# A change to a kernel

A Trainium2 kernel in raw Bass. Each change is traced through the code before it is run; then its result is given, and at the end why.

## The inputs

From the reference program:

~~~python
D_MODEL = 1024
BATCH = 1
SEQ = 512
DEPTH = 1
N_MIXERS = 4
MIX_WIDTH = 256
HEAD_DIM = 64
N_HEADS = 4
NORM_EPS = 1e-6
NEG_INF = -1e30
GDN_CONV = 4
GDN_CHUNK = 64
SG_CHUNK = 128
SG_GROUPS = 4
SG_GROUP_DIM = MIX_WIDTH // SG_GROUPS
RWKV_DECAY_RANK = 64
RWKV_A_RANK = 64
RWKV_GN_EPS = 64e-5
RW_WIDTH = 3 * MIX_WIDTH + RWKV_DECAY_RANK + RWKV_A_RANK
NSA_KV_DIM = HEAD_DIM
NSA_CMP_LEN = 32
NSA_CMP_STRIDE = 16
NSA_CMP_RATIO = NSA_CMP_LEN // NSA_CMP_STRIDE
NSA_CMP_HIDDEN = 64
NSA_SEL_BLOCK = 64
NSA_N_SEL = 8
NSA_FORCE_BONUS = 1e4
NSA_WINDOW = 256
NSA_Q_BLOCK = 128
NSA_SEL_Q_BLOCK = 64
IN_SPLITS = (
    3 * MIX_WIDTH,
    N_HEADS,
    N_HEADS,
    MIX_WIDTH,
    MIX_WIDTH,
    MIX_WIDTH,
    MIX_WIDTH,
    RW_WIDTH,
    MIX_WIDTH,
    MIX_WIDTH,
    6 * NSA_KV_DIM,
    3 * N_HEADS,
    MIX_WIDTH,
    N_MIXERS * D_MODEL,
)
IN_OFFSETS = tuple(sum(IN_SPLITS[: i + 1]) for i in range(len(IN_SPLITS) - 1))
D_IN = sum(IN_SPLITS)
DEPTH_2 = 2
def setup_inputs(seed=0):
    out = dict(first_inputs(seed))
    for name, value in second_inputs(seed + 1).items():
        if name != "x":
            out[name + "_2"] = value
    return out
def setup_inputs(seed=0):
    import zlib
    import numpy as np
    out = dict(_drawn_inputs(seed))
    spreads = {}
    factors = {'sg_ln_gain': 4.47,
     'sg_ln_bias': 8.0,
     'sg_b_s': 3.12,
     'rw_w_up': 5.35,
     'rw_a0': 5.534,
     'rw_k_k': 4.156,
     'rw_k_a': 4.079,
     'rw_gn_bias': 8.0,
     'nsa_cmp_pos': 6.628,
     'norm_mix_g_2': 8.0,
     'norm_mlp_g_2': 2.785,
     'qk_gain_a_2': 8.0,
     'lambda_a_2': 6.512,
     'subln_g_a_2': 8.0,
     'qk_gain_b_2': 8.0,
     'gate_bias_2': 8.0}
    for name, (base, spread) in spreads.items():
        noise = np.random.default_rng([zlib.crc32(name.encode()), seed]).standard_normal(out[name].shape)
        drawn = base * np.exp(spread * noise) if base else spread * noise
        out[name] = jnp.asarray(drawn.astype(out[name].dtype))
    for name, factor in factors.items():
        out[name] = (out[name] * factor).astype(out[name].dtype)
    return out
~~~

## The kernel

This version passes the check below. Parts that the changes do not touch are left out, as marked.

~~~python
import itertools
import math
import numpy as np
import concourse.bass as bass
import concourse.mybir as mybir
from concourse.alu_op_type import AluOpType as ALU
ACT = mybir.ActivationFunctionType
F32 = mybir.dt.float32
F32R = mybir.dt.float32r
I32 = mybir.dt.int32
AX_X = mybir.AxisListType.X
P = 128
T = 512
D = 1024
NT = T // P
ND = D // P
H = 4
E = 64
MIX = 256
EPS = 1e-6
# ... lines 21 to 27 left out
ROOTS_AT = ND * T + NT * 8 + 2 * NT * MIX + 6 * (T + 3) + 7 * (T + 1)
MASKS = 9 * P + 64
KINDS = ("gdn", "rwkv")
LN_AND_EXP = "natural_log_exp_and_others"
class Signal:
# ... lines 33 to 37 left out
    def one(self):
        self.count += 1
        return self.sem, 1
    def dma(self):
        self.count += 16
        return self.sem, 16
    def at(self, k):
        assert k > 0
        return self.sem, self.base + k
    def order_of(self, names):
        self.names = {n: j + 1 for j, n in enumerate(names)}
        assert len(self.names) == len(names)
    def step(self, name):
        assert self.names[name] == self.count - self.base + 1, (name, self.count - self.base)
        return self.one()
    def after(self, name):
        return self.sem, self.base + self.names[name]
    def all_of_stage(self, k):
        return self.sem, self.base + k
# ... lines 57 to 63 left out
def weight_plan(a):
    plan = []
    w = a["w_in"][0]
    for name, ranges in P1_CHUNKS.items():
        width, parts = p1_width(name), []
# ... lines 69 to 105 left out
class Weights:
    def __init__(self, nc, arrays):
        at = (nc.sbuf_base + 31) // 32 * 32
        self.ring = nc.alloc_sbuf_tensor("weight_ring", [P, RING, SLOT], F32)
# ... lines 110 to 118 left out
        def width(key):
# ... lines 120 to 124 left out
        self.before = [max([j for j in range(m) if self.hi_slot[j] == self.hi_slot[m]], default=None)
                       for m in range(len(self.in_parts))]
# ... lines 127 to 130 left out
        for n, (_, parts) in enumerate(self.plan):
            count[n % RING] += 16 * len(parts)
            self.need.append(count[n % RING])
    def take(self, pe, key, width):
        n = self.number[key]
        pe.wait_ge(self.landed[n % RING].sem, self.need[n])
        s = self.ring[:, n % RING, :]
        return s[:, 0:SLOT // width * width].rearrange("p (k c) -> p k c", c=width)
    def piece(self, q):
        m, j = q // PIECES_OF_CHUNK, q % PIECES_OF_CHUNK
        n, width = self.in_parts[m], self.widths[m]
        view = lambda s: s[:, 0:ND * width].rearrange("p (k c) -> p k c", c=width)
        rows = slice(j * ND // PIECES_OF_CHUNK, (j + 1) * ND // PIECES_OF_CHUNK)
        return n, m, [view(s)[:, rows, :] for s in (self.ring[:, n % RING, :], self.hi[self.hi_slot[m]][:],
                                                    self.lo[:, n % RING, :])]
    def split_hi(self, act):
        n, m, (w, hi, _) = self.piece(self.next_hi)
        if self.next_hi % PIECES_OF_CHUNK == 0:
            act.wait_ge(self.landed[n % RING].sem, self.need[n])
            if self.before[m] is not None:
                signal, value = self.released[self.in_parts[self.before[m]]]
                act.wait_ge(signal.sem, value)
        act.activation(hi, w, ACT.Copy).then_inc(self.hi_done, 1)
        self.next_hi += 1
    def split_lo(self, eng):
        n, m, (w, hi, lo) = self.piece(self.next_lo)
        eng.wait_ge(self.hi_done, self.next_lo + 1)
        eng.tensor_tensor(lo, w, hi.bitcast(F32), ALU.subtract).then_inc(self.lo_done, 1)
        self.next_lo += 1
# ... lines 160 to 164 left out
    def parts(self, key):
        n = self.number[key]
        m = self.in_parts.index(n)
        width = self.widths[m]
        view = lambda s: s[:, 0:ND * width].rearrange("p (k c) -> p k c", c=width)
        return view(self.hi[self.hi_slot[m]][:]), view(self.lo[:, n % RING, :])
    def wait_parts(self, pe, key, k):
        m = self.in_parts.index(self.number[key])
        if k % (ND // PIECES_OF_CHUNK) == 0:
            pe.wait_ge(self.lo_done, PIECES_OF_CHUNK * m + k * PIECES_OF_CHUNK // ND + 1)
    def release(self, signal):
        self.released.append((signal, signal.count))
    def feed(self, sp):
        limit = len(self.plan) if self.limit is None else self.limit
        while self.loaded < min(limit, len(self.released) + RING):
# ... lines 180 to 185 left out
            for view, offset, *among in self.plan[n][1]:
# ... lines 187 to 192 left out
                sp.dma_start(dst, view).then_inc(*self.landed[n % RING].dma())
            self.loaded += 1
PIECES_OF_CHUNK = 4
# ... lines 196 to 199 left out
PAR = {}
# ... lines 201 to 217 left out
class Squares:
    def __init__(self, kernel, gain=None):
        self.kernel, self.gain = kernel, gain
        place = lambda j, n: kernel.arena[:, SPLIT_AT - j * T:SPLIT_AT - (j - n) * T].rearrange("p (n t) -> p n t", t=T)
        self.rows = [place(4, 2)] + ([place(6, 2)] if gain else [])
        self.totals = [place(1, 1)[:, 0, :]] + ([place(2, 1)[:, 0, :]] if gain else [])
    def square(self, act, k, src):
        signals = self.kernel
        if k >= 2:
            act.wait_ge(*signals.squares_added.at(max(1, k - 2)))
        if self.gain:
            act.activation(self.rows[1][:, k % 2, :], src, ACT.Square, scale=self.gain(k)).then_inc(*signals.act_order.one())
        act.activation(self.rows[0][:, k % 2, :], src, ACT.Square).then_inc(*signals.row_squared.one())
    def add(self, dve, k):
        signals = self.kernel
        dve.wait_ge(*signals.row_squared.at(k + 1))
        if k >= 2:
            dve.wait_ge(*signals.squares_added.at(k - 1))
        for j in reversed(range(len(self.rows))):
            total = self.totals[j]
            ins = dve.tensor_tensor(total, self.rows[j][:, 0, :] if k == 1 else total, self.rows[j][:, k % 2, :], ALU.add)
            if j:
                ins.then_inc(*signals.dve_order.one())
        ins.then_inc(*signals.squares_added.one())
class Normalisation:
    def __init__(self, kernel, gain, shift, rs, dst, squares=None, first_mean=None):
# ... lines 244 to 250 stand in the diff
            ins = pe.matmul(k.bank[6 + j], k.ones[:], self.squares.totals[j], start=True, stop=True)
        ins.then_inc(*k.squares_summed.one())
    def mean(self, dve):
        k = self.kernel
        dve.wait_ge(*k.squares_summed.at(1))
        if self.first_mean is None:
            ins = dve.tensor_scalar(self.rs, k.bank[6], 1.0 / D, EPS, ALU.mult, ALU.add)
        else:
            dve.tensor_scalar(self.first_mean, k.bank[6], 1.0 / D, EPS, ALU.mult, ALU.add).then_inc(*k.mean_first.one())
            dve.wait_ge(*k.mean_first.at(1))
            ins = dve.scalar_tensor_tensor(self.rs, self.first_mean, EPS * D, k.bank[7], ALU.mult, ALU.add)
        ins.then_inc(*k.mean_done.one())
    def root(self, act):
        k = self.kernel
        act.wait_ge(*k.mean_done.at(1))
        act.activation(self.rs, self.rs, ACT.Ln, scale=1.0 if self.first_mean is None else 1.0 / D)\
           .then_inc(*k.log_done.one())
        act.wait_ge(*k.log_done.at(1))
        act.activation(self.rs, self.rs, ACT.Exp, scale=-0.5).then_inc(*k.root_done.one())
    def first_root(self, act):
        k, mean = self.kernel, self.first_mean
        act.activation(mean, mean, ACT.Ln).then_inc(*k.log_done.one())
# ... lines 273 to 279 stand in the diff
    def vector(self, dve):
        for k in range(ND):
            self.vector_row(dve, k)
    def vector_and_second(self, dve, second, behind=None):
        for k in range(ND + 2):
            if k < ND:
                self.vector_row(dve, k)
            if k >= 2:
                second(k - 2)
            if behind is not None:
                behind(k)
# ... lines 291 to 307 left out
class Modulation:
# ... lines 309 to 318 left out
        self.hi, self.ones = rounded[:, 1024:1536], rounded[:, 1536:1536 + P]
# ... lines 320 to 334 left out
    def load(self, eng):
        k, q = self.kernel, self.loads
        c, half = q // 2, q % 2
        if q >= 2:
            eng.wait_ge(*k.ada_used.at(q - 1))
        eng.dma_start(self.w[:, half], columns(self.source, 512 * c, 512, 4 * half, 4)).then_inc(*k.ada_landed[half].dma())
        self.loads += 1
# ... lines 342 to 359 left out
    def scalar(self, act, n):
        k = self.kernel
        if n == 0:
            act.activation(self.ones, k.ones[:], ACT.Copy).then_inc(*k.mod_ones.one())
# ... lines 364 to 391 left out
        for _ in range(self.steps(n)):
# ... lines 393 to 415 left out
        for j, (at, name) in enumerate(((8, "norm_mix_g_2"), (32, "norm_mlp_g_2"))):
# ... lines 417 to 420 left out
    def __init__(self, kernel, squares, by_class=False):
        self.kernel, self.squares = kernel, squares
# ... lines 423 to 436 left out
class Turns:
# ... lines 438 to 447 left out
    def load(self, eng):
# ... lines 449 to 474 left out
        seq = kernel.order(dve, kernel.dve_order)
# ... lines 476 to 521 left out
class Reach:
# ... lines 523 to 529 left out
    def take(self):
        kernel = self.kernel
        self.lam, self.lsum = kernel.take(2, 2, 2, E), kernel.take(4)
        self.place, self.above = kernel.take(1), kernel.take(3)
    def load(self, eng):
        kernel = self.kernel
        a, landed = kernel.a, kernel.params_landed
        for l in range(2):
            eng.dma_start(kernel.subln[:, l, :], a["subln_g_a_2"][l:l + 1].broadcast_to([P, P])).then_inc(*landed.dma())
            eng.dma_start(self.lam[:, l], a["lambda_a_2"][l:l + 1].rearrange("l a e -> l (a e)")
                          .broadcast_to([P, 4 * E])).then_inc(*landed.dma())
    def scalar(self, act):
        kernel = self.kernel
        act.wait_ge(*kernel.lam_summed.at(1))
        act.activation(self.lsum, self.lsum, ACT.Exp).then_inc(*kernel.lam_done.one())
# ... lines 545 to 553 left out
    def vector(self, dve):
        kernel = self.kernel
        LAM = [0.8 - 0.6 * math.exp(-0.3 * l) for l in range(2)]
        seq = kernel.order(dve, kernel.dve_order)
# ... lines 558 to 576 left out
        dve.wait_ge(*kernel.params_landed.all_of_stage(16 * 4))
# ... lines 578 to 602 left out
    def first_result(self, dve, k):
        kernel = self.kernel
        x, gain = kernel.xT[:, k, :], kernel.par[:, PAR["final_gain"] + k:PAR["final_gain"] + k + 1]
        dve.scalar_tensor_tensor(x, x, gain, kernel.first_roots, ALU.mult, ALU.mult).then_inc(*kernel.dve_order.one())
class Kernel:
    def __init__(self, nc, arrays, out):
        self.nc, self.a, self.out = nc, arrays, out
        Signal.everyone = []
        self.w = Weights(nc, arrays)
        self.banks = nc.alloc_psum_tensor("bank", [P, 8, 512], F32)
        self.bank = [self.banks[:, b, :] for b in range(8)]
        sb = self.sb
        self.xT = sb("xT", [P, ND, T])
        h_at = (nc.sbuf_base + 31) // 32 * 32
        self.hT = sb("hT", [P, ND, T])
        self.ident = sb("ident", [P, P])
        self.ones = sb("ones", [P, P])
        self.par = sb("par", [P, PAR_N])
        at = (nc.sbuf_base + 31) // 32 * 32
        self.arena = sb("arena", [P, ARENA])
# ... lines 623 to 629 left out
                        for j, p in enumerate(("hi", "lo"))]
        self.w.hi = [part(f"chunk_hi_{j}", [SLOT], at + 4 * (CHUNKS_AT + (1 - j) * SLOT)) for j in range(2)]
        self.first_hi = part("first_h_hi", [ND, T], at)
        self.w.hi += [part(f"first_chunk_hi_{j}", [SLOT], at + 4 * (ARENA - (2 - j) * SLOT)) for j in range(2)]
# ... lines 634 to 639 stand in the diff
        self.act_order = Signal(nc, "act_order")
        self.dve_order = Signal(nc, "dve_order")
        self.pool_order = Signal(nc, "pool_order")
        self.act_ready = Signal(nc, "act_ready")
        self.dve_ready = Signal(nc, "dve_ready")
# ... lines 645 to 651 left out
        self.row_squared, self.squares_added = Signal(nc, "row_squared"), Signal(nc, "squares_added")
# ... lines 653 to 678 left out
    def take(self, *dims):
        n = math.prod(dims)
        v = self.arena[:, self.top:self.top + n]
        self.top += n
        assert self.top <= ARENA, (self.top, ARENA)
        if len(dims) == 1:
            return v
        names = "abcd"[:len(dims)]
        return v.rearrange(f"p ({' '.join(names)}) -> p {' '.join(names)}",
                           **{names[j]: dims[j] for j in range(1, len(dims))})
    def end_stage(self, name):
        for s in Signal.everyone:
            s.base = s.count
        if name == STOP:
            with self.nc.Block() as block:
                @block.sync
                def _(sp):
                    for s in self.w.landed:
                        sp.wait_ge(*s.all())
            raise Stop
    def order(self, eng, signal):
        def seq(ins):
            ins.then_inc(*signal.one())
            eng.wait_ge(*signal.all())
        return seq
    def load(self):
        nc, a = self.nc, self.a
# ... lines 706 to 711 stand in the diff
                seq = self.order(pool, self.pool_order)
                pool.memset(self.ones[:], 1.0).then_inc(*self.pool_order.one())
                seq(pool.memset(self.ident[:], 0.0))
                pool.affine_select(out=self.ident[:], in_=self.ident[:], compare_op=ALU.not_equal, fill=1.0,
                                   base=0, pattern=[[-1, P]], channel_multiplier=1).then_inc(*self.pool_ready.one())
# ... lines 717 to 730 stand in the diff
                pe.transpose(self.bank[0][:, n:n + m], rows[0:m, 1, :],
                             self.ident[0:m, 0:m]).then_inc(*self.mm_done.one())
            @block.vector
            def _(dve):
# ... lines 735 to 740 stand in the diff
            def _(act):
                for name, n in PAR_ROWS:
                    c0 = PAR[name]
                    half, r = (0, c0) if c0 < PAR_SPLIT else (1, c0 - PAR_SPLIT)
                    v = a[name]
                    while len(v.shape) > 1:
# ... lines 747 to 804 stand in the diff
        self.after_ys = self.top
        self.ab = self.take(NT, 8)
        self.z_gdn = self.take(NT, MIX)
# ... lines 808 to 810 left out
        assert self.top == ROOTS_AT
# ... lines 812 to 821 left out
        mean, rstd = self.take(NT, H), self.take(NT, H)
        assert self.top <= ARENA - 2 * SLOT
        self.top = after_inputs
# ... lines 825 to 850 left out
        square = acc.rearrange("p a t -> p (a t)").rearrange("p (i c) -> p i c", i=NT)
        layer_dve, layer_act = self.att.mixed, self.att.copied
        layer_dve.order_of(["mean0", "mean", "centred", "sq", "var0", "var", "normed0", "normed1", "normed", "tables"])
        layer_act.order_of(["tanh", "root"])
        qkvT, rwT = self.qkvT, self.rwT
        convolved, shifted = {6 + c: c for c in range(6)}, {12 + c: c for c in range(7)}
        self.mixed_dve.order_of([("conv", c) for c in range(6)] + [("shift", c) for c in range(7)])
        self.mixed_act.order_of([("silu", c) for c in range(6)])
        NB = 8
        h, h_first, h_split, norm = (self.first_hi, self.split_h[1]), self.shifted, self.pool_ready, self.norm
# ... lines 861 to 873 left out
        by_act = list(itertools.accumulate(kind == "tokens" for _, kind, *_ in tiles))
        last = [t + 1 == len(tiles) or tiles[t + 1][0] != tiles[t][0] for t in range(len(tiles))]
        place = [sum(x[0] == tile[0] for x in tiles[:t]) for t, tile in enumerate(tiles)]
# ... lines 877 to 882 stand in the diff
                    if t >= NB:
                        if by_dve[t - NB]:
                            pe.wait_ge(*self.evac_dve.at(by_dve[t - NB]))
# ... lines 886 to 899 left out
                                                stop=k == ND - 1 and b_ == 1)
                    ins.then_inc(*self.mm_done.one())
                    if last[t]:
# ... lines 903 to 909 stand in the diff
                        self.w.split_hi(act)
                    if t - 2 in convolved:
                        c = convolved[t - 2]
# ... lines 913 to 915 left out
                    if (name, i) == ("zz", 1):
                        act.wait_ge(*self.mixed_dve.after(("shift", 6)))
                        act.activation(rwT[0:E, 6, 1:], rwT[0:E, 6, 1:], ACT.Tanh).then_inc(*layer_act.step("tanh"))
                        act.activation(self.cond, self.par[:, PAR["c_2"]:PAR["c_2"] + ND], ACT.Silu)\
                           .then_inc(*self.act_order.one())
                    if (name, i, kind) == ("ab", 1, "tokens"):
                        act.preload_act_table_set(LN_AND_EXP)
                        act.wait_ge(*layer_dve.after("var"))
                        act.activation(rstd, rstd, ACT.Ln).then_inc(*self.act_order.one())
                        act.wait_ge(*self.act_order.all())
                        act.activation(rstd, rstd, ACT.Exp, scale=-0.5).then_inc(*layer_act.step("root"))
                    if kind == "features":
                        continue
                    act.wait_ge(*self.mm_done.at(t + 1))
                    if name in ("ab", "keys"):
                        act.wait_ge(*self.evac_dve.at(by_dve[t]))
# ... lines 932 to 934 left out
                    elif name == "zz":
                        act.activation(self.sg[:, i, 512:], out[:, 0:MIX], ACT.Silu).then_inc(*self.act_order.one())
# ... lines 937 to 942 left out
                for t, (name, kind, i, lo, n) in enumerate(tiles):
                    if name == "keys" and kind == "tokens":
                        act.activation(self.ns[:, i, TM_NG:TM_NG + 12], self.bank[t % NB][:, E:E + 12], ACT.Sigmoid)\
                           .then_inc(*self.act_order.one())
            @block.vector
            def _(dve):
# ... lines 949 to 955 stand in the diff
                    dve.wait_ge(*self.evac_dve.at(c + 1))
                    if c >= 2:
                        dve.wait_ge(*self.mixed_act.after(("silu", c - 2)))
# ... lines 959 to 966 left out
                def shift(c):
                    dve.wait_ge(*self.pool_order.at(2))
                    dve.wait_ge(*self.evac_dve.at(8 + c + 1))
# ... lines 970 to 978 left out
                def normalise():
# ... lines 980 to 996 left out
                    dve.wait_ge(*layer_act.after("root"))
# ... lines 998 to 1017 left out
                for t, (name, kind, i, lo, n) in enumerate(tiles):
# ... lines 1019 to 1027 left out
                    if kind == "features":
                        dve.wait_ge(*self.mm_done.at(t + 1))
                        dve.tensor_copy(features[name][i], out[:]).then_inc(*self.evac_dve.one())
                    elif name == "ab":
                        dve.wait_ge(*self.mm_done.at(t + 1))
                        dve.tensor_copy(self.ab[:, i, :], out[:, 0:8]).then_inc(*self.dve_order.one())
                        dve.tensor_copy(self.ns[:, i, TM_VS:TM_VS + E], out[:, 8 + MIX:n]).then_inc(*self.evac_dve.one())
                    elif name == "keys":
                        dve.wait_ge(*self.mm_done.at(t + 1))
                        dve.tensor_copy(self.ns[:, i, TM_VW:TM_VW + E], out[:, 0:E]).then_inc(*self.evac_dve.one())
            @block.gpsimd
            def _(pool):
# ... lines 1040 to 1043 left out
                pool.wait_ge(*self.mm_done.at(28))
# ... lines 1045 to 1088 left out
    def attention(self, name, units, groups, parts=1, beside=None):
        nc = self.nc
        keep = self.top
# ... lines 1092 to 1111 left out
        with nc.Block() as block:
            @block.tensor
            def _(pe):
# ... lines 1115 to 1153 left out
                def sums(n, u):
# ... lines 1155 to 1228 left out
            def _(sp):
                self.w.feed(sp)
        self.top = keep
        self.end_stage(name)
    def preparations(self):
# ... lines 1234 to 1241 left out
        at = ARENA - MASKS
# ... lines 1243 to 1257 left out
        keep = self.top
# ... lines 1259 to 1279 left out
        with nc.Block() as block:
# ... lines 1281 to 1299 left out
            def _(pool):
                pool.wait_ge(*self.sg_landed.all())
                pool.affine_select(out=w_rows, in_=w_rows, compare_op=ALU.is_ge, fill=0.0, base=0,
                                   pattern=[[0, H], [-1, P]], channel_multiplier=1)\
                    .then_inc(*pool_done.step("w_rows"))
# ... lines 1305 to 1341 left out
            def _(dve):
# ... lines 1343 to 1379 left out
                for g in range(H):
                    dve.wait_ge(*mm.after(f"mixed{g // 2}"))
                    cols = slice(g * E, (g + 1) * E)
# ... lines 1383 to 1397 left out
        self.top = keep
        self.end_stage("preparations")
    def sparse_attention(self):
# ... lines 1401 to 1406 left out
        for i in range(NT):
            qs = [self.nsa_qT[half(h % 2), h // 2, i * P:(i + 1) * P] for h in range(H)]
            kinds = [(0, 0, None), (1, 0, TM_VS), (2, max(0, i - 2), TM_VW)]
            for kind, b0, vcol in kinds:
                g = len(groups)
                part_of[g] = q
                for h in range(H):
# ... lines 1414 to 1422 left out
                    units.append(dict(parts=[part], values=values, group=g,
                                      cols=(h * E, h * E + values[0].shape[-1])))
# ... lines 1425 to 1428 left out
                def take_out(dve, seq, bank, i=i, kind=kind, g=g):
                    q0 = part_of[g]
                    y = self.y_nsa[:, i, :].rearrange("p (h e) -> p h e", h=H)
                    sums = bank[:, 0:MIX].rearrange("p (h e) -> p h e", h=H)
# ... lines 1433 to 1448 left out
        self.top = self.after_mixer_inputs
    def masks(self, pool):
        CH = 64
        seq = self.order(pool, self.pool_order)
# ... lines 1453 to 1481 left out
    def operands(self):
# ... lines 1483 to 1486 left out
        hT = self.hT[:, :, :].rearrange("p k t -> p (k t)")
# ... lines 1488 to 1490 left out
        sq = ring[:, 2 * D:4 * D]
# ... lines 1492 to 1504 left out
        tm.update(B=kk, A=A, R=ec, K=en)
# ... lines 1506 to 1511 left out
        gc, ssk, mean = (self.take(NT * H) for _ in range(3))
# ... lines 1513 to 1534 left out
        with nc.Block() as block:
            @block.tensor
            def _(pe):
# ... lines 1538 to 1543 left out
                def sums(mask, b0):
                    for j in range(2):
                        ins = pe.matmul(self.bank[b0 + j].rearrange("p (i c) -> p i c", i=2), mask,
                                        self.wa[:, 2 * j:2 * j + 2, 0:MIX], start=True, stop=True)
                    return ins
# ... lines 1549 to 1726 left out
                did(dve.tensor_reduce(mean, per_head(b), AX_X, ALU.add), "mean")
# ... lines 1728 to 1743 left out
            def _(sp):
                self.w.feed(sp)
        self.end_stage("operands")
    def inverse(self, kind, buffers, bank0):
# ... lines 1748 to 1757 left out
        bank = [self.bank[bank0 + j] for j in range(2)]
        both = self.banks[:, bank0:bank0 + 2, :]
# ... lines 1760 to 1768 left out
        order = [(s, c) for s in range(H) for c in range(2)]
# ... lines 1770 to 1829 left out
        def scalar(act, i):
# ... lines 1831 to 1846 left out
            for c in range(2):
                ins = act.activation(U[i % 2][rows(c), :], bank[c][rows(c), 0:H * CH], ACT.Copy,
                                     scale=1.0 if gdn else -1.0)
# ... lines 1850 to 1853 left out
        def vector(dve, i):
# ... lines 1855 to 1861 left out
            if gdn:
                D = halves(ins_["D"][:, i, :])
# ... lines 1864 to 1905 left out
    def scan(self, kind, buffers, bank0):
# ... lines 1907 to 1912 left out
        S, Sd, Un, y, square = (buffers[n] for n in ("S", "Sd", "Un", "y", "square"))
        post, mean = buffers["post"], buffers["mean"]
# ... lines 1915 to 2050 left out
    def recurrences(self):
# ... lines 2052 to 2054 left out
        for n, kind in enumerate(KINDS):
# ... lines 2056 to 2061 left out
            buffers.update(S=[state[:, 0:P], state[:, P:]], Sd=more[:, 0:P], post=more[:, P:P + H],
                           mean=more[:, P + H:P + 2 * H])
# ... lines 2064 to 2073 left out
            def _(pe):
                side_by_side(0, pe)
            @block.scalar
            def _(act):
                act.preload_act_table_set(LN_AND_EXP)
                side_by_side(1, act)
            @block.vector
            def _(dve):
                side_by_side(2, dve)
            @block.sync
            def _(sp):
                self.w.feed(sp)
        self.top = self.after_mixer_inputs
        self.end_stage("rwkv")
    def split_products(self, name, tiles, inputs, norm=None, guest=None, tail=None, beside=None):
# ... lines 2089 to 2092 left out
        pieces = []
# ... lines 2094 to 2124 left out
        with nc.Block() as block:
            @block.scalar
            def _(act):
# ... lines 2128 to 2132 left out
                for n in range(len(pieces) + PIECES + (tail is not None)):
                    if guest:
                        guest.scalar(act, n)
                    if n < len(pieces):
# ... lines 2137 to 2141 left out
                        for j, (src, hi, _) in enumerate(splits(n)):
                            if norm is not None and t == 0 and j:
                                act.wait_ge(*norm.ready(k0 + j - 1))
# ... lines 2145 to 2206 left out
            def _(sp):
                if beside is not None:
                    beside.load(sp)
                self.w.feed(sp)
# ... lines 2211 to 2213 left out
    def gated_sum(self, name, mixT, plan, inputs, norm=None, guest=None):
# ... lines 2215 to 2227 left out
                def add(e, seq, ps, c=c, j=j, buf=buf):
                    if j == 0:
                        return e.tensor_tensor(mixT[:, c, :], ps, gates[:, buf, :], ALU.mult)
                    seq(e.tensor_tensor(self.scratch[:], ps, gates[:, buf, :], ALU.mult))
                    return e.tensor_tensor(mixT[:, c, :], mixT[:, c, :], self.scratch[:], ALU.add)
# ... lines 2233 to 2235 left out
        self.split_products(name, tiles, inputs, norm, guest)
        self.top -= 2 * T
    def merge(self):
# ... lines 2239 to 2249 left out
            return branches
        inputs = {0: self.by_k(self.hT, self.split_h)}
        for i in range(4):
# ... lines 2253 to 2258 stand in the diff
        self.top = 0
        turns = Turns(self)
        assert self.top <= self.after_ys
        self.top = before
        col = lambda k: self.par[:, PAR["final_gain"] + k:PAR["final_gain"] + k + 1]
        tail = RowTail(self, Squares(self, col), by_class=True)
        assert self.top <= SPLIT_AT - 8 * T
        self.add_products("out", lambda c: ("out", c), mixT, None, tail, turns)
        self.top = turns.end
        return tail.squares
    def add_products(self, name, key, srcT, scale, tail, beside=None):
        tiles = []
        for c in range(ND):
            k_ = key(c // 4)
            def add(e, seq, ps, c=c):
                x = self.xT[:, c, :]
                if scale is None:
                    by_class = lambda v: v.rearrange("p (m c) -> p c m", c=NT)
                    if c >= 2:
                        e.wait_ge(*self.turned_over.at(c - 1))
                    to = tail.by_class[:, c % 2, :].rearrange("p (c m) -> p c m", c=NT)
                    return e.tensor_tensor(to, by_class(ps), by_class(x), ALU.add)
                return e.scalar_tensor_tensor(x, ps, scale(c), x, ALU.mult, ALU.add)
# ... lines 2282 to 2288 left out
    def queries_keys(self, name, chunks, l, kind, norm=None):
        width = 512
        nc = self.nc
        keep = self.top
        G, NC_ = width // E, width // P
        R = E // 4 // 2
        raw, sq = self.take(3, width), self.obT
# ... lines 2296 to 2309 left out
        with nc.Block() as block:
# ... lines 2311 to 2339 left out
            def _(act):
                def copy(n, c, i):
# ... lines 2342 to 2346 left out
                    act.activation(raw[:, n % 3, :], self.bank[n % 3][:, 0:width], ACT.Copy)\
                       .then_inc(*self.x_landed.one())
                    act.activation(sq[:, n % 2, :], self.bank[n % 3][:, 0:width], ACT.Square)\
                       .then_inc(*squared.one())
                def root(n, c, i):
                    act.wait_ge(*summed.at(n + 1))
                    act.activation(ss[:, n % 3, :], ss[:, n % 3, :], ACT.Ln).then_inc(*self.x_landed.one())
                    act.wait_ge(*self.x_landed.all())
                    act.activation(ss[:, n % 3, :], ss[:, n % 3, :], ACT.Exp, scale=-0.5).then_inc(*rooted.one())
                def empty(n, c, i):
# ... lines 2357 to 2359 left out
                    for j, which in enumerate(chunks[c][1]):
# ... lines 2361 to 2364 left out
                        if j < NC_ - 1:
                            ins.then_inc(*self.x_landed.one())
# ... lines 2367 to 2384 left out
            def _(dve):
                seq = self.order(dve, self.dve_order)
                tt = dve.tensor_tensor
                def sums(n, c, i):
                    dve.wait_ge(*squared.at(n + 1))
                    seq(dve.tensor_reduce(ss[:, n % 3, :], grp(sq[:, n % 2, :]), AX_X, ALU.add))
                    dve.tensor_scalar(ss[:, n % 3, :], ss[:, n % 3, :], 1.0 / E, EPS, ALU.mult, ALU.add)\
                       .then_inc(*summed.one())
                def scale(n, c, i):
# ... lines 2394 to 2413 left out
                def second(k):
                    dve.wait_ge(*h_first.at(k + 1))
                    norm.second_part(dve, h[0][:, k, :], h[1][:, k, :], k).then_inc(*h_split.one())
                def piece(k):
                    if k in (2, 4, 6):
                        self.w.split_lo(dve)
# ... lines 2420 to 2427 left out
            def _(sp):
                self.w.feed(sp)
        self.top = keep
        self.end_stage(name)
    def values(self, name, chunks, moves=None, beside=None):
# ... lines 2433 to 2440 left out
        with nc.Block() as block:
            @block.tensor
            def _(pe):
                for n, (c, i) in enumerate(units):
                    key, width, _ = chunks[c]
# ... lines 2446 to 2491 left out
            def _(sp):
                if beside is not None:
                    beside.load(sp)
                self.w.feed(sp)
                for i in range(NT if moves else 0):
                    sp.wait_ge(*emptied(i))
                    for dst, src in moves(i):
                        sp.dma_start(dst, src).then_inc(*self.moved.dma())
                if moves:
                    sp.wait_ge(*self.moved.all())
        self.end_stage(name)
    def differential(self, l):
        oaT = self.oaT
        keep = self.top
# ... lines 2506 to 2517 left out
        self.top = after_values
# ... lines 2519 to 2521 left out
        for i in range(NT):
            for half in range(2):
# ... lines 2524 to 2535 left out
                def take_out(dve, seq, bank, i=i, half=half, g=g):
                    sums = self.row_sum[:, 8 * g:8 * g + 8].rearrange("p (h c) -> p h c", c=2)[:, :, 0]
# ... lines 2538 to 2544 left out
        sq = self.take(2, D)
# ... lines 2546 to 2581 left out
            def _(pe):
                for i in range(NT):
                    pe.wait_ge(*self.dve_ready.at(NT + i + 1))
                    for h in range(ND):
                        ins = pe.transpose(self.bank[h][:, i * P:(i + 1) * P], o[:, i, h * P:(h + 1) * P],
                                           self.ident[:])
                        if i == NT - 1:
                            ins.then_inc(*self.mm_done.one())
            @block.sync
            def _(sp):
                self.w.feed(sp)
        self.top = keep
        self.end_stage(f"oa{l}")
    def dilated(self, l):
        nc = self.nc
        obT = self.obT
        keep = self.top
# ... lines 2599 to 2663 left out
            def _(act):
                act.activation(ln, self.row_sum, ACT.Ln).then_inc(*self.act_ready.step("ln"))
                act.wait_ge(*self.mm_done.after("far"))
                for c in range(2):
                    act.activation(far_T[:, c, :], self.bank[4 + c][:], ACT.Copy).then_inc(*self.act_ready.step(f"far{c}"))
                act.wait_ge(*self.dve_ready.after("less"))
                act.activation(share[0:H, :], share[0:H, :], ACT.Sigmoid).then_inc(*self.act_ready.step("share"))
# ... lines 2671 to 2691 left out
            def _(sp):
                self.w.feed(sp)
        self.top = keep
        self.end_stage(f"ob{l}")
    def layer(self, l):
        mod = lambda part: (lambda k: self.mods[:, l, 8 * part + k:8 * part + k + 1])
        gain = lambda j: (lambda k: self.gains[:, l, j, k:k + 1])
        keep = self.top
        self.norm = Normalisation(self, gain(0), mod(0), self.scratch[:], self.hT, self.squares)
# ... lines 2701 to 2712 left out
        squares = Squares(self)
        self.add_products(f"out{l}", lambda c: ("out", l, c), mixT, mod(2), RowTail(self, squares))
        self.top = keep
        self.norm = Normalisation(self, gain(1), mod(3), self.scratch[:], self.hT, squares)
        self.mlp(l, mod(5))
        self.top = keep
    def mlp(self, l, gate):
        nc = self.nc
        relu = self.take(2, T)
        square = self.take(2, T)
        guest = Modulation(self, 1, lambda t: 2, (1, 2, 3, 4)) if l == 0 else None
        self.squares = squares = Squares(self) if l == 0 else None
# ... lines 2725 to 2733 left out
        with nc.Block() as block:
            @block.scalar
            def _(act):
# ... lines 2737 to 2749 left out
                for k in range(ND):
                    self.norm.first_part(act, hs[0][:, k, :], k).then_inc(*hi_done.one())
# ... lines 2752 to 2771 left out
            def _(dve):
# ... lines 2773 to 2784 left out
                def second(k):
                    dve.wait_ge(*hi_done.at(k + 2))
                    self.norm.second_part(dve, hs[0][:, k, :], hs[1][:, k, :], k).then_inc(*lo_done.one())
# ... lines 2788 to 2833 left out
            def _(sp):
                self.w.feed(sp)
        self.end_stage(f"down{l}")
    def store(self):
        nc = self.nc
        y = self.take(NT, D)
        with nc.Block() as block:
            @block.tensor
            def _(pe):
                for n in range(8):
                    i, half = n // 2, n % 2
                    for k in range(4):
                        ins = pe.transpose(self.bank[n][:, k * P:(k + 1) * P],
                                           self.xT[:, 4 * half + k, i * P:(i + 1) * P], self.ident[:])
                    ins.then_inc(*self.mm_done.one())
            @block.vector
            def _(dve):
                for n in range(8):
                    dve.wait_ge(*self.mm_done.at(n + 1))
                    dve.tensor_copy(y[:, n // 2, n % 2 * 512:n % 2 * 512 + 512], self.bank[n][:])\
                       .then_inc(*self.evac_dve.one())
            @block.sync
            def _(sp):
                for i in range(NT):
                    sp.wait_ge(*self.evac_dve.at(2 * i + 2))
                    sp.dma_start(self.out[0].rearrange("(m c) d -> c m d", c=NT)[i], y[:, i, :]).then_inc(*self.stored.dma())
# ... lines 2860 to 2868 stand in the diff
        self.operands()
        self.w.limit = None
        self.recurrences()
        self.top = self.after_ys
        self.squares = self.merge()
# ... lines 2874 to 2884 left out
_INS = ['x', 'norm_gain', 'w_in', 'gdn_conv', 'gdn_a_log', 'gdn_dt_bias', 'gdn_norm', 'sg_ln_gain', 'sg_ln_bias',
# ... lines 2886 to 2903 left out
~~~

## The check

Each version is built for the chip and then run in the instruction-level simulator with its race detector on. The run must end, and the outputs must be finite and agree with the reference within bounds. A version can fail by a data race, a semaphore race, a deadlock, NaN or inf, wrong values, a read of memory that it has not written, or a refusal by the build. The simulator fills memory that was never written with NaN and refuses most reads of bytes that still belong to an earlier tile.

## Change 1, to the kernel above

~~~diff
--- before.py
+++ after.py
@@ -244,7 +244,7 @@
         self.kernel = kernel
         self.gain, self.shift, self.rs, self.dst, self.xT = gain, shift, rs, dst, kernel.xT
         self.scaled, self.shifted = kernel.scaled, kernel.shifted
-        self.squares, self.first_mean = squares, first_mean
+        self.squares, self.first_mean, self.open = squares, first_mean, True
     def sums(self, pe):
         k = self.kernel
         for j in reversed(range(len(self.squares.totals))):
@@ -273,7 +273,7 @@
         act.wait_ge(*k.log_done.at(2))
         act.activation(mean, mean, ACT.Exp, scale=-0.5).then_inc(*k.root_done.one())
     def vector_row(self, dve, k):
-        if k == 0 and self.squares is not None:
+        if k == 0 and self.open:
             dve.wait_ge(*self.kernel.root_done.at(1))
         dve.scalar_tensor_tensor(self.dst[:, k, :], self.xT[:, k, :], self.gain(k), self.rs, ALU.mult, ALU.mult)\
            .then_inc(*self.scaled.one())
@@ -634,6 +634,7 @@
         self.top = 0
         self.params_landed = Signal(nc, "params_landed")
         self.x_landed = Signal(nc, "x_landed")
+        self.x_parts = [Signal(nc, f"x_part_landed_{j}") for j in range(4)]
         self.mm_done = Signal(nc, "mm_done")
         self.evac_act = Signal(nc, "evac_act")
         self.evac_dve = Signal(nc, "evac_dve")
@@ -706,6 +707,9 @@
         keep = self.top
         x_tm = self.take(NT, D)
         rows = self.take(2, P)
+        PARTS = 4
+        width = D // PARTS
+        squares = Squares(self)
         with nc.Block() as block:
             @block.gpsimd
             def _(pool):
@@ -717,14 +721,16 @@
             @block.tensor
             def _(pe):
                 pe.wait_ge(*self.pool_ready.at(1))
-                pe.wait_ge(*self.x_landed.all_of_stage(16))
                 for k in range(ND):
+                    if k % (ND // PARTS) == 0:
+                        pe.wait_ge(*self.x_parts[k * PARTS // ND].at(16))
                     for i in range(NT):
                         ins = pe.transpose(self.bank[k][:, i * P:(i + 1) * P], x_tm[:, i, k * P:(k + 1) * P],
                                            self.ident[:])
                     ins.then_inc(*self.mm_done.one())
                 pe.wait_ge(*self.params_landed.all_of_stage(16 * len(PAR_ROWS)))
                 pe.wait_ge(*self.evac_dve.at(1))
+                pe.wait_ge(*self.row_squared.at(1))
                 n = PAR_SPLIT
                 pe.transpose(self.bank[0][:, 0:n], rows[0:n, 0, :], self.ident[0:n, 0:n])
                 m = PAR_N - PAR_SPLIT
@@ -735,6 +741,9 @@
                 for k in range(ND):
                     dve.wait_ge(*self.mm_done.at(k + 1))
                     dve.tensor_copy(self.xT[:, k, :], self.bank[k][:]).then_inc(*self.evac_dve.one())
+                    if k >= 2:
+                        squares.add(dve, k - 1)
+                squares.add(dve, ND - 1)
                 dve.wait_ge(*self.mm_done.at(ND + 1))
                 dve.tensor_copy(self.par[:], self.bank[0][:, 0:PAR_N]).then_inc(*self.evac_dve.one())
             @block.scalar
@@ -747,58 +756,20 @@
                         v = v.rearrange("a b -> (a b)") if len(v.shape) == 2 else v.rearrange("a b c -> a (b c)")
                     act.dma_start(rows[r:r + n, half, :], v.rearrange("(r q) -> r q", q=P))\
                        .then_inc(*self.params_landed.dma())
+                act.preload_act_table_set(LN_AND_EXP)
+                for k in range(ND):
+                    act.wait_ge(*self.mm_done.at(k + 1))
+                    squares.square(act, k, self.bank[k][:])
             @block.sync
             def _(sp):
-                sp.dma_start(x_tm, a["x"][0].rearrange("(i p) d -> p i d", p=P)).then_inc(*self.x_landed.dma())
+                for j in range(PARTS):
+                    cols = slice(j * width, (j + 1) * width)
+                    sp.dma_start(x_tm[:, :, cols], a["x"][0].rearrange("(i p) d -> p i d", p=P)[:, :, cols])\
+                      .then_inc(*self.x_parts[j].dma())
                 self.w.feed(sp)
         self.top = keep
         self.end_stage("load")
-    def rms(self, name, gain, rs):
-        nc = self.nc
-        keep = self.top
-        sq, total = self.take(ND, T), self.take(T)
-        self.norm = Normalisation(self, gain, None, rs, self.hT)
-        pieces = PIECES_OF_CHUNK
-        self.act_ready.order_of([("square", k) for k in range(ND)] + ["root"])
-        self.dve_ready.order_of(["total", "mean"])
-        with nc.Block() as block:
-            @block.scalar
-            def _(act):
-                act.preload_act_table_set(LN_AND_EXP)
-                for k in range(ND):
-                    act.activation(sq[:, k, :], self.xT[:, k, :], ACT.Square).then_inc(*self.act_ready.step(("square", k)))
-                for _ in range(pieces):
-                    self.w.split_hi(act)
-                seq = self.order(act, self.act_order)
-                act.wait_ge(*self.dve_ready.after("mean"))
-                seq(act.activation(rs, rs, ACT.Ln))
-                act.activation(rs, rs, ACT.Exp, scale=-0.5).then_inc(*self.act_ready.step("root"))
-            @block.tensor
-            def _(pe):
-                pe.wait_ge(*self.dve_ready.after("total"))
-                pe.matmul(self.bank[0][:], self.ones[:], total, start=True, stop=True).then_inc(*self.mm_done.one())
-            @block.vector
-            def _(dve):
-                seq = self.order(dve, self.dve_order)
-                dve.wait_ge(*self.act_ready.after(("square", 1)))
-                ins = dve.tensor_tensor(total, sq[:, 0, :], sq[:, 1, :], ALU.add)
-                for k in range(2, ND):
-                    seq(ins)
-                    dve.wait_ge(*self.act_ready.after(("square", k)))
-                    ins = dve.tensor_tensor(total, total, sq[:, k, :], ALU.add)
-                ins.then_inc(*self.dve_ready.step("total"))
-                for _ in range(pieces // 2):
-                    self.w.split_lo(dve)
-                dve.wait_ge(*self.mm_done.at(1))
-                dve.tensor_scalar(rs, self.bank[0][:], 1.0 / D, EPS, ALU.mult, ALU.add)\
-                   .then_inc(*self.dve_ready.step("mean"))
-                for _ in range(pieces - pieces // 2):
-                    self.w.split_lo(dve)
-            @block.sync
-            def _(sp):
-                self.w.feed(sp)
-        self.top = keep
-        self.end_stage(name)
+        return squares
     def first_projection(self):
         nc, a = self.nc, self.a
         self.ysT = self.take(8, T)
@@ -877,6 +848,7 @@
         with nc.Block() as block:
             @block.tensor
             def _(pe):
+                norm.sums(pe)
                 for t, (name, kind, i, lo, n) in enumerate(tiles):
                     key = ("p1", name)
                     w = self.w.parts(key)
@@ -903,7 +875,11 @@
                         self.w.release(self.mm_done)
             @block.scalar
             def _(act):
+                self.w.split_hi(act)
+                norm.root(act)
                 for k in range(ND):
+                    if k % 2 == 0 and k < ND - 2:
+                        self.w.split_hi(act)
                     norm.first_part(act, h[0][:, k, :], k).then_inc(*h_first.one())
                 for t, (name, kind, i, lo, n) in enumerate(tiles):
                     if self.w.next_hi < self.w.pieces_until(("p1", name), place[t] + 1):
@@ -949,7 +925,12 @@
                 def second(k):
                     dve.wait_ge(*h_first.at(k + 1))
                     norm.second_part(dve, h[0][:, k, :], h[1][:, k, :], k).then_inc(*h_split.one())
-                norm.vector_and_second(dve, second)
+                def piece(k):
+                    if k in (2, 4, 6):
+                        self.w.split_lo(dve)
+                norm.mean(dve)
+                self.w.split_lo(dve)
+                norm.vector_and_second(dve, second, piece)
                 seq = self.order(dve, self.dve_order)
                 def convolve(c):
                     dve.wait_ge(*self.pool_order.at(1))
@@ -2253,6 +2234,7 @@
             inputs[2 * i + 1] = self.by_k(ysT, y)[2 * i:2 * i + 2]
         keep = self.top
         guest = Modulation(self, 0, lambda n: 2 if n % 8 == 7 else 1, (2, 3, 5, 7))
+        self.norm.open = False
         self.gated_sum("merge", mixT, plan, inputs, self.norm, guest)
         self.top = keep
         before = self.top
@@ -2860,9 +2842,9 @@
                 sp.wait_ge(*self.stored.all())
         self.end_stage("store")
     def build(self):
-        self.load()
+        squares = self.load()
         col = lambda name: (lambda k: self.par[:, PAR[name] + k:PAR[name] + k + 1])
-        self.rms("rms1", col("norm_gain"), self.arena[:, ROOTS_AT:ROOTS_AT + T])
+        self.norm = Normalisation(self, col("norm_gain"), None, self.arena[:, ROOTS_AT:ROOTS_AT + T], self.hT, squares)
         self.first_projection()
         self.preparations()
         self.sparse_attention()
~~~

### Trace

1. The hunks, in order.
- `Normalisation.__init__` adds `self.open = True`.
- `vector_row` tests `self.open` before its `root_done` wait.
- `Kernel` gains four signals `x_parts`.
- `load` makes `Squares(self)` and splits the x DMA into four 256-column parts. PE waits per part, then on `row_squared.at(1)` before reusing bank 0.
- DVE in `load` interleaves `squares.add`. ACT in `load` preloads the table and squares each `self.bank[k]`.
- `rms` is removed, and `load` returns the squares.
- `first_projection`: PE gets `norm.sums`; ACT gets `split_hi`, `norm.root` and three more `split_hi`; DVE gets `norm.mean` and four `split_lo`.
- `merge` sets `self.norm.open = False`.
- `build` makes the normalisation with `rs` at `ROOTS_AT`.

2. Do the four DMA parts cover what PE reads? Width is 1024/4 = 256 columns, which is two k tiles of 128. PE waits at k = 0, 2, 4, 6 on `x_parts[k * 4 // 8]`, giving 0, 1, 2, 3, each at 16. Each signal has exactly one DMA of +16, so the full count means all of it landed. At k = 7, columns 896:1024 lie in part 3, already awaited. This closes, and no two DMAs share a semaphore.

3. Can the two row slots of `Squares` be overwritten too early? `square` writes `rows[0][:, k % 2]`.
- k = 0 and 1 wait for no add.
- k = 2 reuses slot 0 and waits `squares_added.at(1)`, which is `add(1)`, the reader of slots 0 and 1.
- k = 4 waits at(2), after `add(2)` read slot 0.
- k = 7 waits at(5), after `add(5)` read slot 1.

DVE calls add(1) after copy 2, through add(6) after copy 7, then add(7): seven adds. `add(k)` waits `row_squared.at(k + 1)` and, from k = 2, `squares_added.at(k - 1)`, which covers its own total. The slots and the running sum are ordered.

4. Do these waits form a cycle? Square 2 needs add(1), which needs copy 2 and squares 0 and 1. Copy 2 needs only `mm_done` 3, from PE. Square 7 needs add(5), which follows copy 6. The parameter transposes need copy 0, square 0 and the parameter DMAs, which ACT issues before its squares. No cycle appears.

5. Is bank 0 reused safely by the parameter transposes? PE waits `evac_dve.at(1)` for the DVE copy and now `row_squared.at(1)` for the ACT read. Both readers of bank 0 have completed. DVE's final `par` copy waits `mm_done.at(ND + 1)`. Write after read is closed.

6. Are the two readers of one bank ordered against each other?
- DVE: `dve.wait_ge(*self.mm_done.at(k + 1))`, then `dve.tensor_copy(self.xT[:, k, :], self.bank[k][:])`.
- ACT: `act.wait_ge(*self.mm_done.at(k + 1))`, then `squares.square(act, k, self.bank[k][:])`.

For k = 0 both wait only for `mm_done` 1, and `square` adds no wait since k < 2. Both then stream all 128 partitions and 512 columns of bank 0. For k = 4, ACT also waits for add(2), which DVE issues after copy 3 and before copy 4. That orders ACT after copy 3 only; copy 4 remains free to run beside square 4. At k = 7 the wait is add(5), issued after copy 6, and copy 7 is again open. No ACT step waits on `evac_dve`, and no copy waits on the same k's `row_squared`.

7. Is a pair of reads harmless? The Trainium skill's PSUM page says two different engines on one bank and quadrant at once raise `PSUM_COLLISION`, ScalarE read with VectorE read included, and that colliding readers mostly get wrong data. The kernel elsewhere orders such readers: in `first_projection`, for `"ab"` and `"keys"`, ACT does `act.wait_ge(*self.evac_dve.at(by_dve[t]))` before touching a bank that DVE also reads. The new loop has no such line. The removed `rms` squared from `self.xT` in SBUF, so the exposure is new. The pair stays unordered for all eight banks, and k = 0 becomes ready for both engines on the same increment.

8. Does `first_projection` balance? ACT splits once before root and at k = 0, 2, 4: four hi pieces, equal to `PIECES_OF_CHUNK`. DVE splits once after mean and at 2, 4, 6: four lo pieces. Lo piece 2 needs `hi_done` 2, produced before ACT's first_part 0. Lo piece 4 needs the hi piece issued before first_part 4, which in turn needs a row DVE scaled earlier in its loop. Nothing printed blocks this.

9. Is bank 6 safe for `norm.sums`? `mean` reads bank 6, then signals `mean_done`; root gives `root_done`, and `vector_row` waits for it. The first projection tiles need the split h produced after that, so the later tile on bank 6 follows the read. `rs` is written by `mean`, then by Ln and Exp behind `mean_done` and `log_done`. The totals were written in the previous block. `SPLIT_AT` and the arena overlaps around it are on lines left out.

10. Does the flag break other users? In `merge`, `open = False` skips a `root_done` wait that nothing there would signal, matching the former `squares is None`. Layer normalisations keep True and were given squares. The removed block's order names have no remaining printed user that depended on them.

11. Weighing: semaphore counts, slots and piece counts close. The one open place is ACT's Square and DVE's copy reading `self.bank[k]` after the same `mm_done` with nothing between them, already at bank 0 in the first stage. The forecast is a PSUM bank conflict reported there. The remaining doubt is whether the race check counts two reads.

Verdict before the run: it fails with a data race (chance of passing: 27 in 100).

### Result

The version failed with a data race.

~~~text
PsumBankConflict: PSUM bank conflict (core 0): Activation READ(bank) and the earlier DVE READ(bank) both use PSUM bank 0, partitions 0-31, and nothing orders them: the earlier instruction is DVE instruction #1 and engine Activation is only synchronized with DVE instructions through #0.
Prior Instruction I-119 : DVE TensorCopy wait:S[mm_done]>=1 out=[dt.float32@xT_set:[[4096, 128], [1, 512]]] in=[dt.float32@bank_set:[[4096, 128], [1, 512]]]  update:S[evac_dve]++1
Current Instruction I-170 : ACT Activation wait:S[mm_done]>=1 out=[dt.float32@arena_set+13056:[[31488, 128], [1, 512]]] in=[dt.float32@bank_set:[[4096, 128], [1, 512]], 0, 1, 0] func=ActivationFunctionType.Square  update:S[row_squared]++1
~~~

## Trying a fix

Steps 6 and 7 found this fault. Instruction I-119 is the DVE copy of bank 0 and I-170 the ACT Square, both released by `mm_done` 1. The repair must put each Square behind its bank's copy, which `evac_dve` k + 1 signals, for all eight banks.

~~~diff
--- before.py
+++ after.py
@@ -760,4 +760,5 @@
                 for k in range(ND):
                     act.wait_ge(*self.mm_done.at(k + 1))
+                    act.wait_ge(*self.evac_dve.at(k + 1))
                     squares.square(act, k, self.bank[k][:])
             @block.sync
~~~

Square k now starts after copy k has completed, so the two reads of each bank are ordered. The new risk is a cycle: copy k follows add(k - 2) in DVE order, and that add needs only squares up to k - 2, so none closes. No count or space changes. The remaining doubt is a second fault behind the first, in the left-out arena layout around `SPLIT_AT` or in `first_projection`. A pass is likely. Chance of passing: 82 in 100.

The patched version passed the check.

The run confirms that waiting for `evac_dve` cures the fault; the patched version was not run on a chip. ACT's kept `mm_done` wait is redundant, since the copy already waits for it. The try's "must put each Square behind its bank's copy", "for all eight banks", is too strict: bank 2 was already ordered, because square 2 waits for add(1), issued after copy 2. On the other seven banks a wait of the copy for its Square would order the two reads as well.

## Why change 1 failed

The deciding rule is in the message and on the Trainium skill's PSUM page: two engines may not use one bank and quadrant at once, reads against reads included. Before the change, `rms` squared `self.xT` from SBUF in a later block, so ACT read no bank in `load`.

A chip would be exposed too: by that page, such overlapping reads end the run with status 1004. That the two overlap is likely.

The trace in hindsight. The forecast was right. Step 6 decided it by pairing the two `mm_done` waits, and step 7 supplied the rule. Step 7 is false in "The pair stays unordered for all eight banks". Square 2 waits `squares_added.at(1)`, which is add(1), issued on DVE after copy 2, as step 4 itself recorded; bank 2 is therefore ordered. Banks 0, 1 and 3 to 7 stay open, seven in all. The result settles the doubt in step 11: the checker counts two reads. Step 9 left the arena overlaps around `SPLIT_AT` to lines left out, and step 10 relied on printed users only; the patched version keeps those places and passed.

To carry over. When a change gives a second engine its own read of a PSUM bank in the same quadrant, check for each trip of the loop that one reader is ordered after the other's completion, by its own wait or through a chain of waits. A shared wait on the producing matmul does not order the readers, and waits serving another buffer may cover only some trips.
